# A change to a kernel

A Trainium2 kernel in raw Bass. Each change is traced through the code before it is run; then its result is given, and at the end why.

## The inputs

From the reference program:

~~~python
D_MODEL = 1024
BATCH = 1
SEQ = 256
DEPTH = 2
CHUNK = 64
Q_BLOCK = 128
HEAD_DIM = 64
EPS = 1e-6
NEG_INF = -1e30
A_HEADS = 8
A_KV_HEADS = 2
A_GROUP = A_HEADS // A_KV_HEADS
A_WINDOW = 128
A_WIN_CHUNKS = A_WINDOW // CHUNK
B_HEADS = 8
IDX_HEADS = 8
IDX_DIM = 32
TOPK_MAX = 256
C_HEADS = 8
C_Q_LORA = 384
C_KV_LORA = 256
C_NOPE = 64
C_ROPE = 32
C_V = 64
ROPE_BASE = 10000.0
NUM_BUCKETS = 32
MAX_DISTANCE = 128
N_BRANCH = 3
BRANCH_W = A_HEADS * HEAD_DIM
XA_HEADS = 4
XA_HEAD_DIM = D_MODEL // XA_HEADS
N_MEM = 256
D_FF = 3584
N_EXPERTS = 8
TOP_K_EXPERTS = 2
IN_SPLITS = (A_HEADS * HEAD_DIM, A_KV_HEADS * HEAD_DIM, A_KV_HEADS * HEAD_DIM,
             B_HEADS * HEAD_DIM, HEAD_DIM, HEAD_DIM,
             IDX_HEADS * IDX_DIM, IDX_DIM, IDX_HEADS,
             C_Q_LORA, C_KV_LORA, C_ROPE,
             N_BRANCH * D_MODEL)
IN_COLS = sum(IN_SPLITS)
kernel_name = "chunk_causal_hybrid_gated_mixers_moe"
~~~

The reference program's inputs, by name, type and shape:

~~~text
x: float32 [1, 256, 1024]
mem: float32 [1, 256, 1024]
rel_bias: float32 [32, 16]
norm_mix: float32 [2, 1024]
w_in: float32 [2, 1024, 5448]
sinks: float32 [2, 8]
mla_q_norm: float32 [2, 384]
mla_kv_norm: float32 [2, 256]
mla_w_uq: float32 [2, 384, 768]
mla_w_ukv: float32 [2, 256, 1024]
w_branch: float32 [2, 3, 512, 1024]
w_out: float32 [2, 1024, 1024]
norm_xa: float32 [2, 1024]
norm_mem: float32 [2, 1024]
xa_wq: float32 [2, 1024, 1024]
xa_wkv: float32 [2, 1024, 2048]
xa_wo: float32 [2, 1024, 1024]
norm_ffn: float32 [2, 1024]
ffn_w_gu: float32 [1, 1024, 7168]
ffn_w_down: float32 [1, 3584, 1024]
moe_w_router: float32 [1, 1024, 8]
moe_b_router: float32 [1, 8]
moe_w_gu: float32 [1, 8, 1024, 7168]
moe_w_down: float32 [1, 8, 3584, 1024]
final_norm: float32 [1024]
~~~

## The kernel

This version passes the check below. Parts that the changes do not touch are left out, as marked.

~~~python
from contextlib import ExitStack, contextmanager
import numpy as np
import concourse.bass as bass
from concourse import mybir
F32 = mybir.dt.float32
F32R = mybir.dt.float32r
I32 = mybir.dt.int32
ALU = mybir.AluOpType
ACT = mybir.ActivationFunctionType
AX = mybir.AxisListType
P = 128
S = 256
NT = S // P
D = 1024
KD = D // P
DEPTH = 2
# ... lines 17 to 19 left out
HD = 64
A_H, A_KV = 8, 2
B_H, I_H, I_D, TOPK = 8, 8, 32, 64
C_H, C_NOPE, C_ROPE, C_V, C_QL, C_KVL = 8, 64, 32, 64, 384, 256
C_QK = C_NOPE + C_ROPE
CHUNK = 64
# ... lines 26 to 36 left out
PIECE_SLOTS = 4
PIECE = 1024
UNITS = F // 512 * 6
PIECES = 2 * UNITS
C_IDENT, C_IOTA, C_TRI, C_ONES = 0, 128, 256, 384
# ... lines 42 to 66 left out
class Tally:
    def __init__(self, nc, ctx, known):
        self.nc, self.ctx, self.known = nc, ctx, known
        self.total, self.steps, self.per_trip = {}, {}, {}
# ... lines 71 to 76 left out
        self.total[s] = 0
        self.names[s] = name
        return s
    def mark(self, sem, *step, by=1):
        self.total[sem] += by
        self.last = (self.names[sem], self.total[sem], self.loop)
        if step:
            self.steps[step] = self.last
        return by
    def same(self, *step):
        self.steps[step] = self.last
# ... lines 88 to 96 left out
    def at(self, *step):
        if self.known is None:
            return 1
        name, value, loop = self.known[0][step]
        if loop is None or loop != self.loop:
            return value
        return (self.pair if name in self.by_pair else self.i) * self.known[1][(loop, name)] + value
    @contextmanager
    def perhaps(self):
        after = dict(self.total)
        yield
        self.total = after
# ... lines 109 to 121 left out
        before = dict(self.total)
# ... lines 123 to 133 left out
    def pairs(self, eng, loop, n):
        before = dict(self.total)
# ... lines 136 to 146 left out
class Columns:
    def __init__(self, name, source, rows, col, width, number, unit0, piece0):
        self.name, self.width, self.number = name, width, number
        kt = rows // P
        self.kt = kt
        per_unit = min(kt, RAW // width)
        per_piece = min(per_unit, PIECE // width)
        self.units, self.pieces = [], []
        for k0 in range(0, kt, per_unit):
            ku = min(per_unit, kt - k0)
            self.units.append((source, k0, ku, col, width))
            for q in range(0, ku, per_piece):
                kp = min(per_piece, ku - q)
                self.pieces.append((unit0 + len(self.units) - 1, q * width, k0 + q, kp))
        self.unit0, self.piece0 = unit0, piece0
        self.end = piece0 + len(self.pieces)
def plan(w):
    blocks, units, pieces, order = {}, [], [], []
    segments = []
    number = 0
    def product(l, name, source, rows, col, cols, step=512):
        nonlocal number
        for b, c in enumerate(range(0, cols, step)):
            blk = Columns((l, name, b), source, rows, col + c, min(step, cols - c), number, len(units), len(pieces))
            blocks[(l, name, b)] = blk
            units.extend(blk.units)
            pieces.extend(blk.pieces)
            order.append(blk)
            number += 1
    def loop_segment(l, trips):
        segments.append((len(units), len(pieces), trips))
        for _ in range(UNITS * trips):
            units.append(None)
        for _ in range(PIECES * trips):
            pieces.append(None)
    for l in range(DEPTH):
        w_in = w["w_in"][l]
        product(l, "PA", w_in, D, 0, 768)
# ... lines 185 to 192 stand in the diff
        product(l, "GC", w_in, D, COL_G + 2 * D, D)
        product(l, "YC", w["w_branch"][l, 2], 512, 0, D)
        product(l, "WO", w["w_out"][l], D, 0, D)
        product(l, "XK", w["xa_wkv"][l], D, 0, D)
        product(l, "XQ", w["xa_wq"][l], D, 0, D)
        product(l, "XV", w["xa_wkv"][l], D, D, D)
        product(l, "XO", w["xa_wo"][l], D, 0, D)
# ... lines 200 to 202 left out
BLOCKS = [(c, min(WIDE, F - c)) for c in range(0, F, WIDE)]
# ... lines 204 to 212 left out
    for j, (col, width) in enumerate(BLOCKS):
# ... lines 214 to 219 left out
def trunk(nc, a, out, consts, onehot, known):
    with ExitStack() as ctx:
        tally = Tally(nc, ctx, known)
        mark, same, now, at, previous, final = tally.mark, tally.same, tally.now, tally.at, tally.previous, tally.final
        blocks, units, pieces, order, segments = plan(a)
        room = [nc.sbuf_base if not callable(nc.sbuf_base) else nc.sbuf_base()]
        room[0] = (room[0] + 31) // 32 * 32
        def place(name, shape, dt=F32, offset=None):
            size = int(np.prod(shape[1:])) * 4
            if offset is None:
                offset = room[0]
                room[0] += (size + 31) // 32 * 32
            return nc.alloc_sbuf_tensor_at(name, shape, dt, offset=offset)
        whi = place("whi", [P, PIECE_SLOTS, PIECE], F32R)
        wlo = place("wlo", [P, PIECE_SLOTS, PIECE], F32R)
        hT_hi = place("hT_hi", [P, KD, S], F32R)
        hT_lo = place("hT_lo", [P, KD, S], F32R)
        region = room[0]
# ... lines 238 to 243 left out
        biasB = place("biasB", [P, B_H, S])
# ... lines 245 to 253 left out
        K1 = 1024
# ... lines 255 to 257 left out
        tokC = place("tokC", [P, NT, 672], offset=h_at)
        score = place("score", [P, NT, S], offset=h_at + 5632)
# ... lines 260 to 267 stand in the diff
        pT = {"A": pTA, "B": pTB, "C": pTC}
        cT_hi = place("cT_hi", [P, 5, S], F32R, offset=region + 12 * K1)
        cT_lo = place("cT_lo", [P, 5, S], F32R, offset=region + 17 * K1)
        qCT = place("qCT", [P, C_H, S], offset=region + 22 * K1)
        kCT = place("kCT", [P, C_H, S], offset=region + 30 * K1)
# ... lines 273 to 277 left out
        vC = place("vC", [P, NT, C_H, C_V], offset=region + 43 * K1)
# ... lines 279 to 282 left out
        oT_lo = place("oT_lo", [P, 4, S], F32R, offset=region + 52 * K1 + 512)
# ... lines 284 to 290 stand in the diff
        onehot_sb = place("onehot_sb", [BUCKETS, 384], offset=region)
# ... lines 292 to 342 left out
        bank_full = [sem(f"bank{b}_full") for b in range(8)]
        act_freed = [sem(f"bank{b}_freed_by_act") for b in range(8)]
        dve_freed = [sem(f"bank{b}_freed_by_dve") for b in range(8)]
        freed = (act_freed, dve_freed)
        bias_stored = sem("bias_stored")
        bias_loaded = [sem(f"bias{m}_loaded") for m in "AB"]
# ... lines 349 to 365 left out
        high_ready = sem("high_ready")
        k_rope_ready = sem("k_rope_ready")
        lora_loaded = sem("lora_loaded")
        low_ready = sem("low_ready")
# ... lines 370 to 383 left out
        piece_used = sem("piece_used")
# ... lines 385 to 389 left out
        rope_step = sem("rope_step")
# ... lines 391 to 416 left out
        bank = [ctx.enter_context(nc.psum_tensor(f"bank{b}", [P, 512], F32)) for b in range(8)]
        ident = cst[:, C_IDENT:C_IDENT + P]
        def heads(ap, n):
            return ap.rearrange("p (h k) -> p h k", h=n)
# ... lines 421 to 432 left out
        for blk in order:
# ... lines 434 to 438 left out
        class Splitter:
# ... lines 440 to 456 left out
            def to(self, end):
                while self.next < end:
                    blk = piece_block[self.next]
                    u, off, _, kp = blk.pieces[self.next - blk.piece0]
# ... lines 461 to 467 left out
            def upto(self, l, name, b, k):
                self.to(min(blocks[(l, name, b)].piece0 + k + 2, self.limit(l)))
# ... lines 470 to 474 left out
        for blk in order:
            for p_ in range(blk.piece0, blk.end):
                piece_block[p_] = blk
        def lin_bank(l, name, b, t):
            return 2 * (blocks[(l, name, b)].number % 2) + t
# ... lines 480 to 495 left out
        def pair_banks(t):
            if t == 0:
                return [(4, [0, 2, 4, 6]), (5, [1, 3, 5, 7])]
            return [(4, [0, 2]), (5, [1, 3]), (6, [4, 6]), (7, [5, 7])]
# ... lines 500 to 506 left out
        def prob_jobs(m, t):
# ... lines 508 to 510 left out
            return [(4 + 2 * kt + g, pT[m][kt][:, 4 * g:4 * g + 4, :], heads(bank[4 + 2 * kt + g][:, :], 4))
                    for kt in range(nk // P) for g in range(2)]
        def xprob_bank(t, mt):
            return 4 + 2 * t + mt
        def xpv_bank(hh):
            return 4 + hh
        def TA(l):
            return [(4 + t, qAT[:, :, t * P:(t + 1) * P], heads(bank[4 + t][:, :], 4)) for t in range(NT)] + \
# ... lines 519 to 530 stand in the diff
            return [(tokAB[:, t, 512 + P * g:512 + P * g + P].rearrange("p (n d) -> p n d", n=2), twice(b[:, 64 * g:64 * g + 64], 2), 1.0)
                    for g in range(2)] + [(vA[:, t, :], b[:, 128:256], 1.0)]
        def pb1(b, t):
            return [(tokAB[:, t, 512:640].rearrange("p (n d) -> p n d", n=2), twice(b[:, 0:64], 2), 1.0),
                    (vB[:, t, :], b[:, 64:128], 1.0),
                    (tokAB[:, t, 640:896], b[:, 128:384], 1.0),
# ... lines 537 to 554 stand in the diff
        }
        LAST = {"experts": "experts end", "experts2": "experts2 end"}
# ... lines 557 to 561 left out
        def dense_pe(pe, turn_rest, turn_next):
            def turn_hidden(g, ready):
                for t in range(NT):
                    pe.wait_ge(dve_freed[2 + t], ready[t])
# ... lines 566 to 569 left out
            def piece(p, jobs, half=None, hidden=None):
                pe.wait_ge(high_ready, at("high", p))
# ... lines 572 to 952 left out
        def mixer_dve(dve, sp_, g, meanwhile=lambda n: None, later=lambda: None):
# ... lines 954 to 1114 left out
        def _(sp):
            n = 0
            def straight(l):
                nonlocal n
                while units[n] is not None:
                    src, k0, ku, col, width = units[n]
# ... lines 1121 to 1187 left out
        def _(pool):
# ... lines 1189 to 1218 left out
            def rope(l):
# ... lines 1220 to 1222 left out
                def turn(x1, x2, c, s_, tmp, key):
                    for n, (o, x_, y_) in enumerate(((tmp[0], x1, c), (tmp[1], x2, s_), (tmp[2], x1, s_), (tmp[3], x2, c))):
                        pool.tensor_tensor(o, x_, y_, ALU.mult).then_inc(rope_step, mark(rope_step, l, key, n))
                        pool.wait_ge(rope_step, at(l, key, n))
                    pool.tensor_tensor(x1, tmp[0], tmp[1], ALU.subtract).then_inc(rope_step, mark(rope_step, l, key, 4))
                    pool.wait_ge(rope_step, at(l, key, 4))
                    pool.tensor_tensor(x2, tmp[2], tmp[3], ALU.add).then_inc(rope_step, mark(rope_step, l, key, "done"))
                    pool.wait_ge(rope_step, at(l, key, "done"))
                for t in range(NT):
# ... lines 1232 to 1250 stand in the diff
                    load_gain(0, (l, "mix", "gain"), a["norm_mix"][l])
                    pool.memset(xrows[:, :], 0.0).then_inc(pool_step, mark(pool_step, "no rows"))
                    pool.wait_ge(pool_step, at("no rows"))
                    pool.dma_start(h_rows.ap().rearrange("(e p) d -> p e d", p=P), xrows[:, :].unsqueeze(1).to_broadcast([P, E, D])).then_inc(
# ... lines 1255 to 1257 left out
                pool.dma_start(lora_gain[:, 0:C_QL], a["mla_q_norm"][l].partition_broadcast(P)).then_inc(
                    lora_loaded, mark(lora_loaded, l, "lora_q", by=16))
                pool.dma_start(lora_gain[:, C_QL:], a["mla_kv_norm"][l].partition_broadcast(P)).then_inc(
# ... lines 1261 to 1263 left out
                for t in range(NT):
                    pool.wait_ge(freed[t][lin_bank(l, "PA", 1, t)], at("evac", l, "PA", 1, t))
# ... lines 1266 to 1370 left out
        def _(act):
# ... lines 1372 to 1393 left out
            def evac(l, name, b, t, parts, func=ACT.Copy):
                bk = lin_bank(l, name, b, t)
                act.wait_ge(summed(l, name, b, t), at("lin", l, name, b, t))
                for i, (dst, src, sc) in enumerate(parts(bank[bk])):
                    ins = act.activation(dst, src, func, scale=half_rstd(l, t) if func == ACT.Tanh else
                                         rstd(l, "mix", t) if name in FROM_X else sc)
                    if i == len(parts(bank[bk])) - 1:
                        ins.then_inc(act_freed[bk], mark(act_freed[bk], "evac", l, name, b, t))
            def softmax(l, m, t, n_heads, nk, buf, extra=None, name=None, b0=0):
                st = sstats[:, MIX[m], t]
                act.wait_ge(max_ready, at(l, m, "nmax", t))
                for hh in range(n_heads):
                    act.activation(buf[:, hh, 0:nk], buf[:, hh, 0:nk], ACT.Exp, bias=st[:, 0, hh:hh + 1],
                                              accum_out=st[:, 1, hh:hh + 1]).then_inc(
# ... lines 1408 to 1412 left out
            def normalise(l, m, t, buf):
                st = sstats[:, MIX[m], t]
                act.wait_ge(inverse_ready, at(l, m, "inverse", t))
# ... lines 1416 to 1421 stand in the diff
                        act.wait_ge(bank_full[b], at(l, key, i))
                        act.activation(dst, src, ACT.Copy).then_inc(act_freed[b], mark(act_freed[b], l, key, i, "out"))
            def probs_out(l, m, t):
                if t and m != "A":
                    act.wait_ge(bank_full[PV_BANK[t - 1]], at(l, m, "pv", t - 1))
                take_out(l, (m, "pT", t), prob_jobs(m, t))
            def weighed_high(l, m, t):
                act.wait_ge(bank_full[PV_BANK[t]], at(l, m, "pv", t))
                if t == 0 and m != "A":
                    act.wait_ge(piece_used, at("lin", l, "YA" if m == "B" else "YB", 1, 1))
                act.activation(oT_hi[:, :, t * P:(t + 1) * P], heads(bank[PV_BANK[t]][:, :], 4), ACT.Copy).then_inc(
                    high_copied, mark(high_copied, l, m, "oT_hi", t))
            def turned_part_high(l, name, b, hi):
                for u in range(2):
                    bk = lin_bank(l, name, b, u)
                    act.wait_ge(summed(l, name, b, u), at("lin", l, name, b, u))
                    act.activation(hi[:, 4 * b + 2 * u:4 * b + 2 * u + 2, :], heads(bank[bk][:, :], 2), ACT.Copy).then_inc(
# ... lines 1439 to 1479 left out
            for l in range(DEPTH):
# ... lines 1481 to 1535 left out
                c0, _ = cols(l, "lora")
                for t in range(NT):
                    act.wait_ge(freed[t][lin_bank(l, "PC", 1, t)], at("evac", l, "PC", 1, t))
                    act.wait_ge(freed[t][lin_bank(l, "PC", 0, t)], at("evac", l, "PC", 0, t))
# ... lines 1540 to 1549 left out
                for t in range(NT):
                    for q, kts in enumerate((4, 1)):
# ... lines 1552 to 1568 stand in the diff
                softmax(l, "B", 1, 8, S, smB[1], name="GB")
                probs_out(l, "B", 0)
                sp_.upto(l, "GB", 1, 0)
                normalise(l, "B", 1, smB[1])
                weighed_high(l, "B", 0)
# ... lines 1574 to 1700 left out
        def _(pe):
            def linear(l, name, b, hi, lo, *turned, first=0, last=None, ahead_of_low=None):
                blk = blocks[(l, name, b)]
# ... lines 1704 to 1747 left out
            def linear_turned(l, name, b, hi, lo, *turned, first=0, last=None):
                blk = blocks[(l, name, b)]
# ... lines 1750 to 1764 left out
                for n_, (u_, off, k0, kp) in list(enumerate(blk.pieces))[first:last]:
                    p = blk.piece0 + n_
                    pe.wait_ge(high_ready, at("high", p))
                    if turned == ("memT",):
                        pe.wait_ge(high_copied, at("hi", l, "memT", k0 + kp - 1))
                    for t in range(NT):
                        if turned and turned != ("memT",) and k0 % 4 == 0:
                            pe.wait_ge(high_copied, at("hi", l, *turned, t, k0 // 4))
                    products(p, k0, kp, whi, hi)
                    if turned == ("memT",):
                        pe.wait_ge(mem_low, at("lo", l, "memT", k0 + kp - 1))
                    for t in range(NT):
                        if turned and turned != ("memT",) and k0 % 4 == 0:
                            pe.wait_ge(dve_freed[4 + 2 * t + k0 // 4], at("lo", l, *turned, t, k0 // 4))
                    products(p, k0, kp, whi, lo)
                    pe.wait_ge(low_ready, at("low", p))
# ... lines 1781 to 1786 stand in the diff
                    ins = pe.transpose(bank[b][0:rows, col:col + P], src, ident)
                ins.then_inc(bank_full[b], mark(bank_full[b], *key))
# ... lines 1789 to 1806 left out
            def band_scores(l):
                for t in range(NT):
                    for b, _ in band_banks(t):
                        fill(pe, b, "dve")
                    for i in range(4):
                        for par in range(2):
                            rows = slice(64 * par, 64 * par + 64)
                            for c in range(2):
                                q0, k0 = t * P + CHUNK * c, t * CHUNK * (1 + c)
# ... lines 1816 to 1819 left out
            def turn_probs(l, m, t, buf):
                for i, (b, _, _) in enumerate(prob_jobs(m, t)):
                    kt, g = i // 2, i % 2
# ... lines 1823 to 1874 left out
            for l in range(DEPTH):
# ... lines 1876 to 1910 left out
                for i in range(4):
                    pe.wait_ge(freed[i % 2][4 + i], at(l, "TB", i, "out"))
# ... lines 1913 to 1922 left out
                for t in range(NT):
                    pe.wait_ge(norm_ready, at(l, "lora", "h", t))
                    turn([(tokC[:, t, j * P:(j + 1) * P], P, j * P) for j in range(4)], 4 + 2 * t, "dve", l, "TC", t, 0)
                    turn([(tokC[:, t, 512:640], P, 0)], 5 + 2 * t, "dve", l, "TC", t, 1)
                linear(l, "GA", 1, hT_hi, hT_lo, first=2)
# ... lines 1928 to 1937 stand in the diff
                for t in range(NT):
                    pe.wait_ge(dve_freed[PV_BANK[t]], at(l, "A", "oT", t))
                linear(l, "YA", 0, oT_hi, oT_lo, last=1)
# ... lines 1941 to 1963 stand in the diff
                linear(l, "GB", 0, hT_hi, hT_lo, first=3)
                pairs = [(par, 0, 4) for par in range(2)]
                v_of = lambda kt, par, h0: vB[:, kt, :]
                turn_probs(l, "B", 0, smB[0])
                linear(l, "GB", 1, hT_hi, hT_lo, last=1)
                weigh(l, "B", 0, v_of, pairs)
# ... lines 1970 to 1974 left out
                for t in range(NT):
                    pe.wait_ge(dve_freed[PV_BANK[t]], at(l, "B", "oT", t))
# ... lines 1977 to 2009 left out
                for t in range(NT):
                    for half in range(2):
                        b = 4 + 2 * t + half
                        fill(pe, b, "dve")
                        for i in range(2):
                            hh = 2 * half + i
# ... lines 2016 to 2115 left out
        def _(dve):
# ... lines 2117 to 2157 left out
            def evac(l, name, b, t, parts):
                bk = lin_bank(l, name, b, t)
                dve.wait_ge(summed(l, name, b, t), at("lin", l, name, b, t))
                ps = parts(bank[bk])
                for i, (dst, src, sc) in enumerate(ps):
                    if name in FROM_X or name == "XV":
                        ins = dve.tensor_scalar(dst, src, rstd(l, "mix", t) if name in FROM_X else sc, None, ALU.mult)
                    else:
                        ins = dve.tensor_copy(dst, src)
                    if i == len(ps) - 1:
                        ins.then_inc(dve_freed[bk], mark(dve_freed[bk], "evac", l, name, b, t))
# ... lines 2169 to 2193 left out
            def scaled_scores(l, m, t, heads_of, buf, bias, scale):
                nk = keys_of(m, t)
                for b, hs in heads_of:
                    dve.wait_ge(bank_full[b], at(l, m, "S", t, b))
                    step = hs[1] - hs[0]
                    n = len(hs)
                    if step == 2:
                        dst = buf[:, :, 0:nk].rearrange("p (g two) k -> p two g k", two=2)[:, hs[0] % 2, hs[0] // 2:hs[0] // 2 + n]
                    else:
                        dst = buf[:, hs[0]:hs[0] + n, 0:nk]
                    src = heads(bank[b][:, 0:n * nk], n)
                    if bias is None:
                        ins = dve.tensor_scalar(dst, src, scale, None, ALU.mult)
                    else:
                        table = bias[:, :, t * P:(t + 1) * P] if m == "A" else bias
                        bv = table[:, :, nk - 1::-1].rearrange("p (g two) k -> p two g k", two=2)[:, hs[0] % 2, hs[0] // 2:hs[0] // 2 + n]
                        ins = dve.scalar_tensor_tensor(dst, src, scale, bv, ALU.mult, ALU.add)
                    ins.then_inc(dve_freed[b], mark(dve_freed[b], l, m, "scaled", t, b))
                dve.wait_ge(dve_freed[heads_of[-1][0]], at(l, m, "scaled", t, heads_of[-1][0]))
# ... lines 2213 to 2234 left out
            def normalise(l, m, t, buf):
# ... lines 2236 to 2238 left out
                dve.tensor_tensor(v, v, sstats[:, MIX[m], t, 3, 0:4].unsqueeze(2).to_broadcast([P, 4, keys_of(m, t)]), ALU.mult).then_inc(
                    probs_by_dve, mark(probs_by_dve, l, m, "P by dve", t))
            def add_mask(l, t):
                v = smB[t][:, :, 0:NK[t]]
                dve.wait_ge(mask_ready, at(l, "topk", t))
# ... lines 2244 to 2249 stand in the diff
                        dve.wait_ge(bank_full[b], at(l, key, i))
                        dve.tensor_copy(dst, src).then_inc(dve_freed[b], mark(dve_freed[b], l, key, i, "out"))
            def probs_out(l, m, t):
                if t and m != "A":
                    dve.wait_ge(bank_full[PV_BANK[t - 1]], at(l, m, "pv", t - 1))
                take_out(l, (m, "pT", t), prob_jobs(m, t))
# ... lines 2256 to 2258 left out
            def weighed_low(l, m, t):
# ... lines 2260 to 2262 left out
                dve.tensor_tensor(oT_lo[:, :, ts], heads(bank[b][:, :], 4), oT_hi[:, :, ts].bitcast(F32), ALU.subtract).then_inc(
# ... lines 2264 to 2308 left out
            def topk(l, t, first, last):
                sc = score[:, t, 0:NK[t]]
                for r in range(first, last):
                    dve.max(top8[:, :], sc).then_inc(vector_step, mark(vector_step))
                    dve.wait_ge(vector_step, tally.total[vector_step])
                    dve.match_replace(sc, top8[:, :], sc, TAKEN).then_inc(vector_step, mark(vector_step))
                    dve.wait_ge(vector_step, tally.total[vector_step])
                if last == TOPK // 8:
                    dve.tensor_scalar(sc, sc, 0.5 * TAKEN, NEG, ALU.is_gt, ALU.mult).then_inc(
                        mask_ready, mark(mask_ready, l, "topk", t))
            dve.memset(warm[:, :], 1.0).then_inc(warm_ready, mark(warm_ready, "warm"))
            for l in range(DEPTH):
# ... lines 2321 to 2396 left out
                topk(l, 0, 4, 7)
                sp_.upto(l, "GA", 1, 2)
                topk(l, 0, 7, 8)
                for t in range(NT):
                    for q, kts in enumerate((4, 1)):
                        transposed_low((l, "TC", t, q), cT_hi, cT_lo, 4 * q, t, 4 + 2 * t + q, kts)
# ... lines 2403 to 2433 stand in the diff
                sp_.upto(l, "GB", 0, 2)
                normalise(l, "B", 0, smB[0])
                masked_max(l, "B", 1, 8, S, smB[1])
                masked_line(l, 0)
                scaled_scores(l, "C", 1, line_banks(1), smC[1], None, C_QK ** -0.5)
# ... lines 2439 to 2562 left out
                c0, _ = cols(l, "ffn")
# ... lines 2564 to 2619 left out
def build(fresh, shapes):
    known = None
    for _ in range(2):
# ... lines 2623 to 2626 left out
        onehot = nc.dram_tensor("in_onehot", [BUCKETS, 384], F32, kind="ExternalInput").ap()
        out = nc.dram_tensor("out", [1, S, D], F32, kind="ExternalOutput").ap()
# ... lines 2629 to 2640 stand in the diff
    arrays.update({f"in_{n}": np.ascontiguousarray(laid[n]) for n in LAID})
    r = run_bass_kernel_spmd(nc, [arrays], core_ids=[0])
    return r.results[0]["out"]
~~~

## The check

Each version is built for the chip and then run in the instruction-level simulator with its race detector on. The run must end, and the outputs must be finite and agree with the reference within bounds. A version can fail by a data race, a semaphore race, a deadlock, NaN or inf, wrong values, a read of memory that it has not written, or a refusal by the build. The simulator fills memory that was never written with NaN and refuses most reads of bytes that still belong to an earlier tile.

## Change 1, to the kernel above

~~~diff
--- before.py
+++ after.py
@@ -185,8 +185,10 @@
         product(l, "PB", w_in, D, COL_B, 936)
         product(l, "PC", w_in, D, COL_C, 672, 336)
         product(l, "GA", w_in, D, COL_G, D)
-        product(l, "UQ", w["mla_w_uq"][l], C_QL, 0, C_H * C_QK)
-        product(l, "UKV", w["mla_w_ukv"][l], C_KVL, 0, C_H * (C_NOPE + C_V))
+        product(l, "UQ", w["mla_w_uq"][l], C_QL, 0, C_H * C_QK, C_H * C_QK)
+        number += 1
+        product(l, "UKV", w["mla_w_ukv"][l], C_KVL, 0, C_H * (C_NOPE + C_V), C_H * (C_NOPE + C_V))
+        number += 1
         product(l, "YA", w["w_branch"][l, 0], 512, 0, D)
         product(l, "GB", w_in, D, COL_G + D, D)
         product(l, "YB", w["w_branch"][l, 1], 512, 0, D)
@@ -260,8 +262,8 @@
         smA = [place("smA0", [P, 8, P], offset=region), place("smA1", [P, 8, P], offset=region + 4 * K1)]
         smB = [place("smB0", [P, 8, P], offset=h_at), place("smB1", [P, 8, S], offset=region + 12 * K1)]
         smC = [place("smC0", [P, 8, P], offset=region), place("smC1", [P, 8, S], offset=region + 4 * K1)]
-        qC = place("qC", [P, NT, C_H, C_QK], offset=region)
-        kC = place("kC", [P, NT, C_H, C_QK], offset=region + 6 * K1)
+        qR = place("qR", [P, NT, C_H, 64], offset=region)
+        kR = place("kR", [P, NT, 2, 64], offset=region + 11 * K1)
         pTA = [place(f"pTA{i}", [P, 8, P], offset=region + (12 + 4 * i) * K1) for i in range(2)]
         pTB = [place("pTB0", [P, 8, P], offset=region + 38 * K1), place("pTB1", [P, 8, P], offset=h_at)]
         pTC = [place(f"pTC{i}", [P, 8, P], offset=region + (12 + 4 * i) * K1) for i in range(2)]
@@ -284,7 +286,7 @@
         merged = place("merged", [P, NT, D], offset=region + 56 * K1 + 512)
         gate = place("gate", [P, NT, D], offset=region + 64 * K1 + 512)
         gain = [place(f"gain{i}", [P, D], offset=region + 64 * K1 + 512 + 4 * K1 * i) for i in range(2)]
-        rope_tmp = place("rope_tmp", [P, 4, C_H * 16], offset=region + 28 * K1)
+        rope_tmp = place("rope_tmp", [P, 4, C_H * 16], offset=region + 9 * K1)
         bias_vec = place("bias_vec", [16, 384], offset=region + 4 * K1)
         y_out = place("y_out", [P, NT, D], offset=biasA_at)
         y_junk = place("y_junk", [P, NT, D], offset=biasA_at + 8 * K1)
@@ -519,12 +521,16 @@
                 [(6, kAT[:, :, :], heads(bank[6][:, :], 2))]
         def TB(l):
             return [(4 + i, (qBT, kiT)[i % 2][:, :, i // 2 * P:(i // 2 + 1) * P], heads(bank[4 + i][:, :], 4)) for i in range(4)]
-        def TK(l):
-            return [(4 + i, kCT[0:C_QK, 4 * (i % 2):4 * (i % 2) + 4, i // 2 * P:(i // 2 + 1) * P], heads(bank[4 + i][0:C_QK, :], 4))
-                    for i in range(4)]
-        def TQ(l):
-            return [(4 + i, qCT[0:C_QK, 4 * (i % 2):4 * (i % 2) + 4, i // 2 * P:(i // 2 + 1) * P], heads(bank[4 + i][0:C_QK, :], 4))
-                    for i in range(4)]
+        KR_BANK, QR_BANK = 4, (5, 6)
+        def nope_bank(l, name, u):
+            return lin_bank(l, name, 0, u)
+        def rows_bank(l, name, t):
+            return 2 * ((blocks[(l, name, 0)].number + 1) % 2) + t
+        def nope_jobs(b, u, tile):
+            v = heads(b[:, :], 2)
+            return [(tile[0:64, 4 * u:4 * u + 4:2, :], v[0:64]), (tile[64:P, 4 * u + 1:4 * u + 4:2, :], v[64:P])]
+        def rope_job(b, t):
+            return qR[:, t, :, 0:C_ROPE], heads(b[:, 0:256], C_H)
         def twice(ap, n):
             return ap.unsqueeze(1).to_broadcast([P, n, ap.shape[1]])
         def pa1(b, t):
@@ -537,18 +543,14 @@
                     (tokAB[:, t, 896:1024].rearrange("p (n d) -> p n d", n=4), twice(b[:, 384:416], 4), 1.0),
                     (iw[:, t, :], b[:, 416:424], 1.0)]
         BOTH_DVE = ("YA", "YB", "YC", "WO", "XO", "XV")
-        def uq_dst(t, b):
-            return qC[:, t].rearrange("p h d -> p (h d)")[:, 512 * b:512 + 256 * b]
-        def ukv(bb, t, b):
-            v = heads(bb[:, :], 4)
-            return [(kC[:, t, 4 * b:4 * b + 4, 0:C_NOPE], v[:, :, 0:C_NOPE], 1.0), (vC[:, t, 4 * b:4 * b + 4, :], v[:, :, C_NOPE:], 1.0)]
         J = F // 512
-        def fill(pe, b, reader):
+        def fill(pe, b, *readers):
             if tally.total[b, "act"]:
                 pe.wait_ge(act_freed[b], now(act_freed[b], tally.total[b, "act"]))
             if tally.total[b, "dve"]:
                 pe.wait_ge(dve_freed[b], now(dve_freed[b], tally.total[b, "dve"]))
-            tally.total[b, reader] += 1
+            for reader in readers:
+                tally.total[b, reader] += 1
         MIXERS = {
             "experts": (1, segments[1][0], segments[1][1], E, 0),
             "experts2": (1, segments[1][0] + UNITS * E, segments[1][1] + PIECES * E, E, 1),
@@ -1232,19 +1234,21 @@
                     pool.wait_ge(freed[t][lin_bank(l, "PC", 1, t)], at("evac", l, "PC", 1, t))
                 tmp = [rope_tmp[:, i, 0:32].rearrange("p (t r) -> p t r", t=NT) for i in range(4)]
                 turn(tokC[:, :, 640:656], tokC[:, :, 656:672], cos, sin, tmp, "kr")
-                for t in range(NT):
-                    pool.wait_ge(freed[t][lin_bank(l, "UQ", 1, t)], at("evac", l, "UQ", 1, t))
-                    pool.wait_ge(freed[t][lin_bank(l, "UQ", 0, t)], at("evac", l, "UQ", 0, t))
-                for t in range(NT):
-                    pool.tensor_copy(kC[:, t, :, C_NOPE:C_QK],
-                                                tokC[:, t, 640:672].unsqueeze(1).to_broadcast([P, C_H, C_ROPE])).then_inc(
+                pool.memset(kR[:, :, :, C_ROPE:64], 0.0).then_inc(rope_step, mark(rope_step, l, "krope zero"))
+                for t in range(NT):
+                    pool.tensor_copy(kR[:, t, :, 0:C_ROPE],
+                                                tokC[:, t, 640:672].unsqueeze(1).to_broadcast([P, 2, C_ROPE])).then_inc(
                                                     k_rope_ready, mark(k_rope_ready, l, "krope", t))
                     pool.wait_ge(k_rope_ready, at(l, "krope", t))
+                pool.wait_ge(piece_used, at("lin", l, "UQ", "rope", 1))
+                pool.memset(qR[:, :, :, C_ROPE:64], 0.0).then_inc(rope_step, mark(rope_step, l, "qrope zero"))
+                for t in range(NT):
+                    pool.wait_ge(freed[t][rows_bank(l, "UQ", t)], at("evac", l, "UQ", "rope", t))
                 for t in range(NT):
                     tmp = [rope_tmp[:, i, :].rearrange("p (h r) -> p h r", h=C_H) for i in range(4)]
                     c = cos[:, t].unsqueeze(1).to_broadcast([P, C_H, 16])
                     s_ = sin[:, t].unsqueeze(1).to_broadcast([P, C_H, 16])
-                    turn(qC[:, t, :, 64:80], qC[:, t, :, 80:96], c, s_, tmp, f"qrope{t}")
+                    turn(qR[:, t, :, 0:16], qR[:, t, :, 16:32], c, s_, tmp, f"qrope{t}")
             for l in range(DEPTH):
                 if l:
                     pool.wait_ge(norm_ready, at(l - 1, "ffn", "h", 1, 1))
@@ -1416,6 +1420,29 @@
                 for hh in range(4, 8):
                     act.activation(buf[:, hh, 0:keys_of(m, t)], buf[:, hh, 0:keys_of(m, t)], ACT.Copy, scale=st[:, 3, hh:hh + 1]).then_inc(
                         probs_by_act, mark(probs_by_act, l, m, "P by act", t))
+            def nope_out(l, name, tile):
+                b = nope_bank(l, name, 0)
+                act.wait_ge(bank_full[b], at("lin", l, name, "nope", 0))
+                jobs = nope_jobs(bank[b], 0, tile)
+                act.activation(jobs[0][0], jobs[0][1], ACT.Copy)
+                act.activation(jobs[1][0], jobs[1][1], ACT.Copy).then_inc(act_freed[b], mark(act_freed[b], "evac", l, name, "nope", 0))
+            def rope_out(l):
+                b = rows_bank(l, "UQ", 0)
+                act.wait_ge(bank_full[b], at("lin", l, "UQ", "rope", 0))
+                act.activation(*rope_job(bank[b], 0), ACT.Copy).then_inc(act_freed[b], mark(act_freed[b], "evac", l, "UQ", "rope", 0))
+            def values_out(l):
+                b = rows_bank(l, "UKV", 0)
+                act.wait_ge(bank_full[b], at("lin", l, "UKV", "v", 0))
+                act.activation(vC[:, 0], heads(bank[b][:, :], C_H), ACT.Copy).then_inc(act_freed[b], mark(act_freed[b], "evac", l, "UKV", "v", 0))
+            def key_ropes_out(l):
+                act.wait_ge(bank_full[KR_BANK], at(l, "TKR"))
+                act.activation(kCT[0:64, 1::2, :], bank[KR_BANK][0:64, 0:S].unsqueeze(1).to_broadcast([64, 4, S]), ACT.Copy).then_inc(
+                    act_freed[KR_BANK], mark(act_freed[KR_BANK], l, "TKR", "out", 0))
+            def query_ropes_out(l):
+                for t, b in enumerate(QR_BANK):
+                    act.wait_ge(bank_full[b], at(l, "TQR", t))
+                    act.activation(qCT[0:64, 1::2, t * P:(t + 1) * P], heads(bank[b][0:64, :], 4), ACT.Copy).then_inc(
+                        act_freed[b], mark(act_freed[b], l, "TQR", t, "out", 0))
             def take_out(l, key, jobs):
                 for i, (b, dst, src) in enumerate(jobs):
                     if i % 2 == 0:
@@ -1552,17 +1579,18 @@
                         transposed_high((l, "TC", t, q), cT_hi, 4 * q, t, 4 + 2 * t + q, kts)
                 sp_.upto(l, "UQ", 0, 0)
                 gates(l, "GA", 1)
+                sp_.upto(l, "UKV", 0, -1)
+                nope_out(l, "UQ", qCT)
                 sp_.upto(l, "UKV", 0, 0)
-                for b in range(2):
-                    evac(l, "UQ", b, 0, lambda bb: [(uq_dst(0, b), bb[:, 0:512 - 256 * b], 1.0)])
+                rope_out(l)
                 sp_.upto(l, "YA", 0, 0)
-                for b in range(2):
-                    evac(l, "UKV", b, 0, lambda bb: ukv(bb, 0, b))
+                nope_out(l, "UKV", kCT)
+                values_out(l)
                 sp_.upto(l, "YA", 1, 0)
                 sp_.upto(l, "GB", 0, 0)
-                take_out(l, "TK", TK(l))
+                key_ropes_out(l)
                 softmax(l, "B", 0, 8, P, smB[0])
-                take_out(l, "TQ", TQ(l))
+                query_ropes_out(l)
                 sp_.upto(l, "GB", 0, 1)
                 sp_.upto(l, "GB", 0, 2)
                 normalise(l, "B", 0, smB[0])
@@ -1781,6 +1809,60 @@
                     products(p, k0, kp, wlo, hi).then_inc(piece_used, mark(piece_used, "used", p))
                 if last in (None, len(blk.pieces)):
                     same("lin", l, name, b, 1)
+            def nope_products(l, name, first_kt, n_):
+                blk = blocks[(l, name, 0)]
+                u_, off, k0, kp = blk.pieces[n_]
+                p = blk.piece0 + n_
+                for n, (side, x_, ready, key) in enumerate(((whi, cT_hi, high_ready, "high"), (whi, cT_lo, None, None), (wlo, cT_hi, low_ready, "low"))):
+                    if ready is not None:
+                        pe.wait_ge(ready, at(key, p))
+                    for u in range(2):
+                        for i in range(2):
+                            c = 256 * u + 128 * i
+                            ins = pe.matmul(bank[nope_bank(l, name, u)][:, i * S:(i + 1) * S], side[:, p % PIECE_SLOTS, c:c + P], x_[:, first_kt + k0, :],
+                                            start=n == 0 and k0 == 0 and i == 0, stop=n == 2 and k0 == blk.kt - 1 and i == 1)
+                        if n == 2 and k0 == blk.kt - 1:
+                            b = nope_bank(l, name, u)
+                            ins.then_inc(bank_full[b], mark(bank_full[b], "lin", l, name, "nope", u))
+            def queries_c(l):
+                blk = blocks[(l, "UQ", 0)]
+                for u in range(2):
+                    fill(pe, nope_bank(l, "UQ", u), ("act", "dve")[u])
+                for n_ in range(3):
+                    nope_products(l, "UQ", 0, n_)
+                for t in range(NT):
+                    fill(pe, rows_bank(l, "UQ", t), ("act", "dve")[t])
+                for k in range(3):
+                    p = blk.piece0 + k
+                    for n, (side, x_) in enumerate(((whi, cT_hi), (whi, cT_lo), (wlo, cT_hi))):
+                        ropes = side[:, p % PIECE_SLOTS, C_H * C_NOPE:blk.width]
+                        for t in range(NT):
+                            b = rows_bank(l, "UQ", t)
+                            ins = pe.matmul(bank[b][:, 0:256], x_[:, k, t * P:(t + 1) * P], ropes, start=n == 0 and k == 0, stop=n == 2 and k == 2)
+                            if n == 2 and k == 2 and t == 0:
+                                ins.then_inc(bank_full[b], mark(bank_full[b], "lin", l, "UQ", "rope", 0))
+                    ins.then_inc(piece_used, mark(piece_used, "used", p))
+                same("lin", l, "UQ", "rope", 1)
+            def keys_values_c(l):
+                blk = blocks[(l, "UKV", 0)]
+                for u in range(2):
+                    fill(pe, nope_bank(l, "UKV", u), ("act", "dve")[u])
+                for n_ in range(2):
+                    nope_products(l, "UKV", 3, n_)
+                for t in range(NT):
+                    fill(pe, rows_bank(l, "UKV", t), ("act", "dve")[t])
+                for k in range(2):
+                    p = blk.piece0 + k
+                    for n, (side, x_) in enumerate(((whi, cT_hi), (whi, cT_lo), (wlo, cT_hi))):
+                        values = side[:, p % PIECE_SLOTS, C_H * C_NOPE:blk.width]
+                        for t in range(NT):
+                            b = rows_bank(l, "UKV", t)
+                            ins = pe.matmul(bank[b][:, 0:512], x_[:, 3 + k, t * P:(t + 1) * P], values,
+                                            start=n == 0 and k == 0, stop=n == 2 and k == 1)
+                            if n == 2 and k == 1 and t == 0:
+                                ins.then_inc(bank_full[b], mark(bank_full[b], "lin", l, "UKV", "v", 0))
+                    ins.then_inc(piece_used, mark(piece_used, "used", p))
+                same("lin", l, "UKV", "v", 1)
             def turn(jobs, b, by, *key):
                 fill(pe, b, by)
                 for src, rows, col in jobs:
@@ -1928,10 +2010,8 @@
                 for t in range(NT):
                     for q in range(2):
                         pe.wait_ge(dve_freed[4 + 2 * t + q], at("lo", l, "TC", t, q))
-                linear(l, "UQ", 0, cT_hi, cT_lo)
-                linear(l, "UQ", 1, cT_hi, cT_lo)
-                linear(l, "UKV", 0, cT_hi[:, 3:5], cT_lo[:, 3:5])
-                linear(l, "UKV", 1, cT_hi[:, 3:5], cT_lo[:, 3:5])
+                queries_c(l)
+                keys_values_c(l)
                 q_of = lambda hh: qBT[64 * (hh % 2):64 * (hh % 2) + 64, hh // 2]
                 k_of = lambda hh: kBT[64 * (hh % 2):64 * (hh % 2) + 64]
                 scores(l, "B", 0, pair_banks(0), q_of, k_of)
@@ -1941,23 +2021,33 @@
                 scores(l, "B", 1, pair_banks(1), q_of, k_of)
                 linear(l, "YA", 0, oT_hi, oT_lo, first=1)
                 linear(l, "YA", 1, oT_hi, oT_lo, last=1)
+                pe.wait_ge(rope_step, at(l, "krope zero"))
                 for t in range(NT):
                     pe.wait_ge(k_rope_ready, at(l, "krope", t))
-                    for b in range(2):
-                        pe.wait_ge(freed[t][lin_bank(l, "UKV", b, t)], at("evac", l, "UKV", b, t))
-                for i, (b, _, _) in enumerate(TK(l)):
-                    turn([(kC[:, i // 2, 4 * (i % 2) + j, :], C_QK, j * P) for j in range(4)], b, ("act", "dve")[i % 2], l, "TK", i)
+                fill(pe, KR_BANK, "act", "dve")
+                for t in range(NT):
+                    ins = pe.transpose(bank[KR_BANK][:, t * P:(t + 1) * P], kR[:, t].rearrange("p n r -> p (n r)"), ident)
+                ins.then_inc(bank_full[KR_BANK], mark(bank_full[KR_BANK], l, "TKR"))
                 linear(l, "YA", 1, oT_hi, oT_lo, first=1)
                 linear(l, "GB", 0, hT_hi, hT_lo, last=1)
                 pe.wait_ge(rope_step, at(l, "qrope1", "done"))
-                for i, (b, _, _) in enumerate(TQ(l)):
-                    turn([(qC[:, i // 2, 4 * (i % 2) + j, :], C_QK, j * P) for j in range(4)], b, ("act", "dve")[i % 2], l, "TQ", i)
+                for t, b in enumerate(QR_BANK):
+                    fill(pe, b, "act", "dve")
+                    pairs = qR[:, t].rearrange("p (i n) r -> p i (n r)", n=2)
+                    for i in range(4):
+                        ins = pe.transpose(bank[b][:, i * P:(i + 1) * P], pairs[:, i], ident)
+                    ins.then_inc(bank_full[b], mark(bank_full[b], l, "TQR", t))
                 linear(l, "GB", 0, hT_hi, hT_lo, first=1, last=2)
-                q_of = lambda hh: qCT[0:C_QK, hh]
-                k_of = lambda hh: kCT[0:C_QK, hh]
-                for i in range(4):
-                    pe.wait_ge(freed[i % 2][4 + i], at(l, "TK", i, "out"))
-                    pe.wait_ge(freed[i % 2][4 + i], at(l, "TQ", i, "out"))
+                rows_of = lambda hh: slice(0, P if hh % 2 else C_QK)
+                q_of = lambda hh: qCT[rows_of(hh), hh]
+                k_of = lambda hh: kCT[rows_of(hh), hh]
+                for name in ("UQ", "UKV"):
+                    for u in range(2):
+                        pe.wait_ge(freed[u][nope_bank(l, name, u)], at("evac", l, name, "nope", u))
+                for e in range(2):
+                    pe.wait_ge(freed[e][KR_BANK], at(l, "TKR", "out", e))
+                    for t, b in enumerate(QR_BANK):
+                        pe.wait_ge(freed[e][b], at(l, "TQR", t, "out", e))
                 scores(l, "C", 0, line_banks(0), q_of, k_of)
                 linear(l, "GB", 0, hT_hi, hT_lo, first=2, last=3)
                 scores(l, "C", 1, line_banks(1), q_of, k_of)
@@ -2244,6 +2334,29 @@
                 dve.tensor_tensor(v, v, score[:, t, 0:NK[t]].unsqueeze(1).to_broadcast([P, 8, NK[t]]), ALU.add).then_inc(
                     masked, mark(masked, l, "masked", t))
                 dve.wait_ge(masked, at(l, "masked", t))
+            def nope_out(l, name, tile):
+                b = nope_bank(l, name, 1)
+                dve.wait_ge(bank_full[b], at("lin", l, name, "nope", 1))
+                jobs = nope_jobs(bank[b], 1, tile)
+                dve.tensor_copy(*jobs[0])
+                dve.tensor_copy(*jobs[1]).then_inc(dve_freed[b], mark(dve_freed[b], "evac", l, name, "nope", 1))
+            def rope_out(l):
+                b = rows_bank(l, "UQ", 1)
+                dve.wait_ge(piece_used, at("lin", l, "UQ", "rope", 1))
+                dve.tensor_copy(*rope_job(bank[b], 1)).then_inc(dve_freed[b], mark(dve_freed[b], "evac", l, "UQ", "rope", 1))
+            def values_out(l):
+                b = rows_bank(l, "UKV", 1)
+                dve.wait_ge(piece_used, at("lin", l, "UKV", "v", 1))
+                dve.tensor_copy(vC[:, 1], heads(bank[b][:, :], C_H)).then_inc(dve_freed[b], mark(dve_freed[b], "evac", l, "UKV", "v", 1))
+            def key_ropes_out(l):
+                dve.wait_ge(bank_full[KR_BANK], at(l, "TKR"))
+                dve.tensor_copy(kCT[64:C_QK, 0::2, :], bank[KR_BANK][64:C_QK, 0:S].unsqueeze(1).to_broadcast([C_ROPE, 4, S])).then_inc(
+                    dve_freed[KR_BANK], mark(dve_freed[KR_BANK], l, "TKR", "out", 1))
+            def query_ropes_out(l):
+                for t, b in enumerate(QR_BANK):
+                    dve.wait_ge(bank_full[b], at(l, "TQR", t))
+                    dve.tensor_copy(qCT[64:C_QK, 0::2, t * P:(t + 1) * P], heads(bank[b][64:C_QK, :], 4)).then_inc(
+                        dve_freed[b], mark(dve_freed[b], l, "TQR", t, "out", 1))
             def take_out(l, key, jobs):
                 for i, (b, dst, src) in enumerate(jobs):
                     if i % 2 == 1:
@@ -2403,31 +2516,31 @@
                 sp_.upto(l, "UQ", 0, 0)
                 topk(l, 1, 0, 4)
                 sp_.upto(l, "UQ", 0, 1)
-                for b in range(2):
-                    evac(l, "UQ", b, 1, lambda bb: [(uq_dst(1, b), bb[:, 0:512 - 256 * b], 1.0)])
-                    sp_.upto(l, "UKV", 0, b - 1)
+                nope_out(l, "UQ", qCT)
+                sp_.upto(l, "UKV", 0, -1)
+                rope_out(l)
+                sp_.upto(l, "UKV", 0, 0)
+                topk(l, 1, 4, 6)
+                nope_out(l, "UKV", kCT)
                 sp_.upto(l, "YA", 0, 0)
-                topk(l, 1, 4, 6)
-                for b in range(2):
-                    evac(l, "UKV", b, 1, lambda bb: ukv(bb, 1, b))
-                    if b == 0:
-                        for t in range(NT):
-                            dve.wait_ge(k_rope_ready, at(l, "krope", t))
-                        dve.wait_ge(bias_loaded[1], at("bias", 1))
-                        scaled_scores(l, "B", 0, pair_banks(0), smB[0], biasB, HD ** -0.5)
-                        topk(l, 1, 6, 8)
+                values_out(l)
+                for t in range(NT):
+                    dve.wait_ge(k_rope_ready, at(l, "krope", t))
+                dve.wait_ge(bias_loaded[1], at("bias", 1))
+                scaled_scores(l, "B", 0, pair_banks(0), smB[0], biasB, HD ** -0.5)
+                topk(l, 1, 6, 8)
                 sp_.upto(l, "YA", 1, 0)
                 scaled_scores(l, "B", 1, pair_banks(1), smB[1], biasB, HD ** -0.5)
                 for t in range(NT):
                     merge(l, "YA", 0, t, True)
                 sp_.upto(l, "GB", 0, -1)
-                take_out(l, "TK", TK(l))
+                key_ropes_out(l)
                 sp_.upto(l, "GB", 0, 0)
                 add_mask(l, 0)
                 masked_max(l, "B", 0, 8, P, smB[0])
                 for t in range(NT):
                     merge(l, "YA", 1, t, True)
-                take_out(l, "TQ", TQ(l))
+                query_ropes_out(l)
                 sp_.upto(l, "GB", 0, 1)
                 add_mask(l, 1)
                 scaled_scores(l, "C", 0, line_banks(0), smC[0], None, C_QK ** -0.5)
@@ -2629,12 +2742,20 @@
         tally = trunk(nc, a, out, consts, onehot, known)
         known = (tally.steps, tally.per_trip, tally.length)
     return nc
+def turned_columns(inputs):
+    q = np.asarray(inputs["mla_w_uq"]).reshape(DEPTH, C_QL, C_H, C_QK)
+    kv = np.asarray(inputs["mla_w_ukv"]).reshape(DEPTH, C_KVL, C_H, C_NOPE + C_V)
+    swapped = [h + 1 - 2 * (h % 2) for h in range(C_H)]
+    q = np.concatenate([q[..., :C_NOPE].reshape(DEPTH, C_QL, -1), q[:, :, swapped, C_NOPE:].reshape(DEPTH, C_QL, -1)], 2)
+    kv = np.concatenate([kv[..., :C_NOPE].reshape(DEPTH, C_KVL, -1), kv[..., C_NOPE:].reshape(DEPTH, C_KVL, -1)], 2)
+    return np.ascontiguousarray(q), np.ascontiguousarray(kv)
 def kernel(**inputs):
     import concourse.bacc as bacc
     from concourse.bass_utils import run_bass_kernel_spmd
     arrays = {f"in_{n}": np.ascontiguousarray(inputs[n]) for n in _INS}
     nc = build(lambda: bacc.Bacc("TRN2", target_bir_lowering=False, num_devices=1), {n: list(arrays[f"in_{n}"].shape) for n in _INS})
     arrays["in_consts"], arrays["in_onehot"] = constants()
+    arrays["in_mla_w_uq"], arrays["in_mla_w_ukv"] = turned_columns(inputs)
     laid = {"memT": arrays["in_mem"][0].T.reshape(KD, P, MEM).transpose(1, 0, 2),
             "xT": arrays["in_x"][0].T.reshape(KD, P, S).transpose(1, 0, 2),
             "cols": np.stack([arrays["in_norm_mix"][0], np.asarray(inputs["norm_mem"])[0], np.asarray(inputs["norm_mem"])[1], arrays["in_norm_ffn"][1]]).reshape(4, KD, P).transpose(2, 0, 1)}
~~~

### Trace

1. The hunks, in order.
- plan: UQ and UKV become single blocks of width 768 and 1024, each followed by `number += 1`.
- `qC`, `kC` give way to `qR` (region+0) and `kR` (region+11K); `rope_tmp` moves to region+9K.
- `TK`, `TQ` give way to `KR_BANK, QR_BANK = 4, (5, 6)`, `nope_bank`, `rows_bank`, `nope_jobs`, `rope_job`.
- `uq_dst`, `ukv` go; `fill` counts several readers.
- Pool: memsets of `kR`, `qR` padding, copy into `kR`, new waits, rope on `qR`.
- ACT: five new copy-out functions and their calls.
- PE: `nope_products`, `queries_c`, `keys_values_c`; transposes into banks 4, 5, 6; new waits; `rows_of`.
- DVE: five new copy-out functions and a reordered schedule.
- Host: `turned_columns` permutes the weight columns.

2. Pieces and banks. `PIECE // width` is 1024//768 = 1 and 1024//1024 = 1, so UQ has 3 pieces and UKV 2, matching `range(3)` and `range(2)`. All three UQ pieces are live together, and `PIECE_SLOTS = 4` holds them. `RAW` is left out; it must be at least 1024. With UQ numbered N, UKV is N+2 and YA is N+4, so the parity of later blocks is unchanged. Both nope products use one pair of banks among 0 to 3, and both `rows_bank` products use the other pair. `fill` before each waits for the previous reader.

3. Accumulation in `nope_products`. Columns 0:256 (i=0) and 256:512 (i=1) share a bank. `start=n == 0 and k0 == 0 and i == 0` is set only on the first matmul. The i=1 group finds its bits clear and overwrites, then accumulates. This is the first idiom that the Trainium skill, PSUM — Partial Sum Buffer, gives for disjoint columns. Closed.

4. Layout. With `c = 256*u + 128*i`, output rows 0:64 are head 4u+2i and rows 64:128 are head 4u+2i+1. `nope_jobs` puts even heads at rows 0:64 and odd heads at rows 64:128. `swapped` is [1,0,3,2,...], so in a `qR` pair slot 0 holds the odd head. After the transpose, rows 0:32 are the odd head's rope, 32:64 zero, 64:96 the even head's rope. ACT sends rows 0:64 to `qCT[0:64, 1::2]` and DVE sends rows 64:96 to `qCT[64:C_QK, 0::2]`. `rows_of` gives 128 rows for odd heads and 96 for even heads, all written. The values agree, and no NaN padding is read.

5. Space. `qR` is 2·8·64·4 = 4096 B at 0–4K, `rope_tmp` 4·128·4 = 2048 B at 9–11K, `kR` 2·2·64·4 = 1024 B at 11–12K. `cT_hi` starts at 12K. They do not overlap. All three lie inside the old `qC`/`kC` range 0–12K, but `kR` and `rope_tmp` are now touched before UQ is evacuated. `smA` covers 0–8K only. The placements near region in lines 238–257 are left out.

6. Are early writes to `qCT` and `kCT` ordered? `qCT` (22–30K) and `kCT` (30–38K) are now written right after the UQ and UKV matmuls instead of at TK/TQ. The old `rope_tmp` at 28K would have collided with `qCT`; the move closes that. `cT_lo` ends at 22K. Other tenants of 22–38K sit in lines left out.

7. Pool memsets. `qR` memset waits on `piece_used` at ("lin", l, "UQ", "rope", 1), which follows the A scores on PE; it writes columns 32:64, while `rope_job` writes 0:32. The bytes are disjoint. The "krope zero" increment on `rope_step` follows a waited "done", and PE waits on it. "qrope zero" is not waited on by Pool, but the next increment is from the same queue and PE waits on "qrope1 done", a larger value. The wait for ("qrope0", 0) needs both increments, so only one set meets it. Whether the exact value "krope zero" could be met by another increment: the next one, "qrope zero", comes after `pool.wait_ge(k_rope_ready, ...)` on the same queue. This is a weak spot, not a shown fault.

8. Do ACT and DVE read bank 4 together? PE runs `fill(pe, KR_BANK, "act", "dve")`, transposes twice, then makes one increment of `bank_full[4]` at (l, "TKR").
ACT: `act.wait_ge(bank_full[KR_BANK], at(l, "TKR"))`, then reads `bank[KR_BANK][0:64, 0:S]`.
DVE: `dve.wait_ge(bank_full[KR_BANK], at(l, "TKR"))`, then reads `bank[KR_BANK][64:C_QK, 0:S]`.
No wait orders the two reads. ACT touches partitions 0–63, quadrants 0 and 1. DVE touches partitions 64–95, quadrant 2. The Trainium skill, PSUM — Partial Sum Buffer, states that two engines collide on one bank × quadrant, reads included, and that different quadrants of one bank ran clean. By the chip's rule the pair is legal. The same split holds for banks 5 and 6: `bank[b][0:64, :]` against `bank[b][64:C_QK, :]`. The page's simple guard is by whole bank, and this code relies on the finer one.

9. Removed waits. Pool lost its waits on the UQ evacuations before the `kC` copy; `kR` no longer depends on them. PE lost the waits on UKV evacuation before TK; the new loop `for name in ("UQ", "UKV")` waits on the nope copies before the C scores. The old waits also covered `vC`. No PE line now names ("evac", l, "UKV", "v"). On ACT, `values_out` precedes `key_ropes_out`, and on DVE likewise; PE waits on `freed[e][KR_BANK]` "TKR out" for both. The Trainium skill, PSUM — Partial Sum Buffer, calls these queues strict FIFO, which is issue order. More firmly, YA block 1 has number N+5 and reuses the `rows_bank` pair, so its fill waits on the `values_out` increments; the body of `linear` is left out.

10. First copies in `nope_out` carry no increment; only `jobs[1]` does. The passing `evac` signals on its last part in the same manner, and both copies read the same bank from one engine with disjoint destinations; the order rests on the in-order queue.

11. Deadlock? `queries_c` frees pieces only in its rope loop. ACT calls `sp_.upto(l, "UKV", 0, -1)`, splitting up to UKV piece 0, the fourth slot, before `nope_out`; that needs only a GA piece freed. `upto("UKV", 0, 0)` needs UQ piece 0 used, which follows the nope matmuls with no dependence on `rope_out`. DVE's `upto("UQ", 0, 1)` covers all three UQ pieces. ACT's earlier `upto("UQ", 0, 0)` covers two, then `gates(l, "GA", 1)`, then the third. `upto("YA", 0, 0)` on ACT needs UQ pieces 2 and UKV 0's predecessors: YA piece 0 takes UQ1's slot and YA piece 1 takes UQ2's slot, both freed in `queries_c`. No cycle appears.

12. Weighing. Layout and accumulation close on printed lines. The riskiest new access is the unordered ACT and DVE read of banks 4, 5, 6; it is closed by the partition slices `[0:64]` and `[64:C_QK]`, which fall in different quadrants. The early writes to `kR`, `rope_tmp`, `qCT`, `kCT` depend partly on placements left out. A race is the likeliest fault if one exists, but the printed lines show none, so a pass is forecast.

Verdict before the run: it passes the check (chance of passing: 56 in 100).

### Result

The version passed the check. It also gave the right result on a Trainium2 chip.

## Why change 1 passed

A near version failed with a data race:

~~~text
PsumBankConflict: PSUM bank conflict (core 0): Activation READ(bank2) and the earlier DVE READ(bank2) both use PSUM bank 2, partitions 0-31, and nothing orders them: the earlier instruction is DVE instruction #137 and engine Activation is only synchronized with DVE instructions through #133.
Prior Instruction I-14151 : DVE TensorCopy wait:S[piece_used]>=31 out=[dt.float32@qR_77_set+512:[[1024, 128], [64, 8], [1, 32]]] in=[dt.float32@bank2_set+256:[[512, 128], [1, 256]]]  update:S[bank2_freed_by_dve]++1
[cut]
~~~

From that version to this one (the hunks that bear on the fault; one other is left out):

~~~diff
--- before.py
+++ after.py
@@ -531,5 +531,5 @@
             return [(tile[0:64, 4 * u:4 * u + 4:2, :], v[0:64]), (tile[64:P, 4 * u + 1:4 * u + 4:2, :], v[64:P])]
         def rope_job(b, t):
-            return qR[:, t, :, 0:C_ROPE], heads(b[:, t * 256:(t + 1) * 256], C_H)
+            return qR[:, t, :, 0:C_ROPE], heads(b[:, 0:256], C_H)
         def twice(ap, n):
             return ap.unsqueeze(1).to_broadcast([P, n, ap.shape[1]])
@@ -1429,5 +1429,5 @@
             def rope_out(l):
                 b = rows_bank(l, "UQ", 0)
-                act.wait_ge(piece_used, at("lin", l, "UQ", "rope"))
+                act.wait_ge(bank_full[b], at("lin", l, "UQ", "rope", 0))
                 act.activation(*rope_job(bank[b], 0), ACT.Copy).then_inc(act_freed[b], mark(act_freed[b], "evac", l, "UQ", "rope", 0))
             def values_out(l):
@@ -1831,6 +1831,6 @@
                 for n_ in range(3):
                     nope_products(l, "UQ", 0, n_)
-                b = rows_bank(l, "UQ", 0)
-                fill(pe, b, "act", "dve")
+                for t in range(NT):
+                    fill(pe, rows_bank(l, "UQ", t), ("act", "dve")[t])
                 for k in range(3):
                     p = blk.piece0 + k
@@ -1838,8 +1838,10 @@
                         ropes = side[:, p % PIECE_SLOTS, C_H * C_NOPE:blk.width]
                         for t in range(NT):
-                            ins = pe.matmul(bank[b][:, t * 256:(t + 1) * 256], x_[:, k, t * P:(t + 1) * P], ropes,
-                                            start=n == 0 and k == 0 and t == 0, stop=n == 2 and k == 2 and t == 1)
+                            b = rows_bank(l, "UQ", t)
+                            ins = pe.matmul(bank[b][:, 0:256], x_[:, k, t * P:(t + 1) * P], ropes, start=n == 0 and k == 0, stop=n == 2 and k == 2)
+                            if n == 2 and k == 2 and t == 0:
+                                ins.then_inc(bank_full[b], mark(bank_full[b], "lin", l, "UQ", "rope", 0))
                     ins.then_inc(piece_used, mark(piece_used, "used", p))
-                same("lin", l, "UQ", "rope")
+                same("lin", l, "UQ", "rope", 1)
             def keys_values_c(l):
                 blk = blocks[(l, "UKV", 0)]
@@ -2340,6 +2342,6 @@
                 dve.tensor_copy(*jobs[1]).then_inc(dve_freed[b], mark(dve_freed[b], "evac", l, name, "nope", 1))
             def rope_out(l):
-                b = rows_bank(l, "UQ", 0)
-                dve.wait_ge(piece_used, at("lin", l, "UQ", "rope"))
+                b = rows_bank(l, "UQ", 1)
+                dve.wait_ge(piece_used, at("lin", l, "UQ", "rope", 1))
                 dve.tensor_copy(*rope_job(bank[b], 1)).then_inc(dve_freed[b], mark(dve_freed[b], "evac", l, "UQ", "rope", 1))
             def values_out(l):
~~~

The delicate place is PSUM that ACT and DVE both read with no wait between them. The deciding rule is the PSUM rule that step 8 cites: two engines collide on one bank × 32-partition quadrant, reads included and even at disjoint columns; different quadrants or banks run clean. The message agrees.

In the near version both rope products went into one bank, `bank[b][:, t * 256:(t + 1) * 256]` with `b = rows_bank(l, "UQ", 0)`. ACT and DVE each waited only on `piece_used`, then read all 128 partitions. The message names the DVE `TensorCopy` from `bank2_set+256` into `qR` as the earlier access, against an Activation read of bank 2, partitions 0-31. ACT's `rope_out` read that bank after the same wait on `piece_used` and with no wait on DVE. By that rule the two reads would collide on a chip too if they overlapped in time (not run).

Here `b = rows_bank(l, "UQ", t)` gives each token tile its own bank, 2 and 3. ACT reads the first, DVE takes `rows_bank(l, "UQ", 1)`, and `fill` counts one reader per bank.

Banks 4, 5 and 6 keep two unordered readers, but ACT reads `[0:64]` (quadrants 0 and 1) and DVE `[64:C_QK]` (quadrant 2). A token-major product fills all four quadrants, so dividing the rope product between the engines by token tile inside one bank did not separate the readers.

The trace in hindsight. The forecast was right. Step 8 decided it: the bank × quadrant rule, applied to banks 4, 5, 6. No step checked that the two `rope_out` readers use separate banks.

Step 7: "a weak spot" overstates the doubt; in the printed lines only Pool increments `rope_step`, and `pool.wait_ge(k_rope_ready, ...)` separates the two memsets. Step 11: "UKV 0's predecessors" is loose but not false, since those are the UQ pieces; with slots `p % PIECE_SLOTS`, YA pieces 0 and 1 need UQ pieces 1 and 2 used, as the step then says.

Steps 2, 5, 6 and 9 rested on left-out lines (`RAW`, placements, `linear`); step 10 on queue order and the passing `evac`. The pass settles those doubts for the detector.

To carry over. When a change splits the evacuation of a PSUM product between ACT and DVE with no wait between them, check that the two reads fall in different banks or different 32-partition quadrants; disjoint columns of one bank do not separate them.
